# A change to a kernel

A Trainium2 kernel in Tile. Each change is traced through the code before it is run; then its result is given, and at the end why.

## The inputs

From the reference program:

~~~python
D_MODEL = 1024
BATCH = 1
SEQ = 1024
DEPTH = 2
DEC_BATCH = 8
DEC_SEQ = 16
PAST_LEN = 256
CHUNK = 64
Q_BLOCK = 128
D_POOL = D_MODEL // 2
POOL_WINDOWS = (2, 4, 8, 16)
N_POOL_GROUPS = 4
POOL_GROUP = D_POOL // N_POOL_GROUPS
POOL_HIST = max(POOL_WINDOWS) - 1
N_HEADS = 8
HEAD_DIM = 64
QK_DIM = 2 * HEAD_DIM
V_DIM = 2 * HEAD_DIM
Q_WIDTH = N_HEADS * QK_DIM
D_ATT = N_HEADS * V_DIM
ROPE_THETA = 10000.0
LN_EPS = 1e-5
RMS_EPS = 1e-5
ALPHA = (2 * DEPTH) ** 0.25
BETA = (8 * DEPTH) ** -0.25
IN_WIDTHS = (D_POOL, D_POOL, Q_WIDTH, Q_WIDTH, D_ATT, D_ATT, D_MODEL, D_MODEL)
IN_SPLITS = tuple(int(s) for s in np.cumsum(IN_WIDTHS)[:-1])
D_IN = sum(IN_WIDTHS)
kernel_name = "pool_diffattn_deepnorm_stream_step"
_drawn_inputs = setup_inputs
def setup_inputs(seed: int = 0) -> dict:
    key = jax.random.key(seed)
    ks = jax.random.split(key, 20)
    f32 = jnp.float32
    nrm = lambda k, shp: jax.random.normal(k, shp, f32)
    return {
        'x_prompt': nrm(ks[0], (BATCH, SEQ, D_MODEL)),
        'x_sample': nrm(ks[1], (DEC_BATCH, DEC_SEQ, D_MODEL)),
        'cache_k': nrm(ks[2], (DEPTH, DEC_BATCH, PAST_LEN, N_HEADS, QK_DIM)),
        'cache_v': nrm(ks[3], (DEPTH, DEC_BATCH, PAST_LEN, N_HEADS, V_DIM)),
        'state_pool': nrm(ks[4], (DEPTH, DEC_BATCH, POOL_HIST, D_POOL)),
        'ln_in_g': 1.0 + 0.02 * nrm(ks[5], (D_MODEL,)),
        'ln_in_b': 0.02 * nrm(ks[6], (D_MODEL,)),
        'w_in': nrm(ks[7], (DEPTH, D_MODEL, D_IN)) * D_MODEL ** -0.5,
        'w_pool': nrm(ks[8], (DEPTH, N_POOL_GROUPS, POOL_GROUP, POOL_GROUP)) * POOL_GROUP ** -0.5,
        'pool_scale': 1.0 + 0.02 * nrm(ks[9], (DEPTH, D_POOL)),
        'lambda_qk': 0.1 * nrm(ks[10], (DEPTH, 4, HEAD_DIM)),
        'subln_w': 1.0 + 0.02 * nrm(ks[11], (DEPTH, V_DIM)),
        'w_a': nrm(ks[12], (DEPTH, D_POOL, D_MODEL)) * (D_POOL ** -0.5) * BETA,
        'w_b': nrm(ks[13], (DEPTH, D_ATT, D_MODEL)) * (D_ATT ** -0.5) * BETA,
        'w_o': nrm(ks[14], (DEPTH, D_MODEL, D_MODEL)) * (D_MODEL ** -0.5) * BETA,
        'ln_g': 1.0 + 0.02 * nrm(ks[15], (DEPTH, D_MODEL)),
        'ln_b': 0.02 * nrm(ks[16], (DEPTH, D_MODEL)),
    }
def setup_inputs(seed=0):
    import zlib
    import numpy as np
    out = dict(_drawn_inputs(seed))
    spreads = {}
    factors = {'state_pool': 4.568,
     'ln_in_g': 2.679,
     'pool_scale': 23.392,
     'lambda_qk': 8.0,
     'subln_w': 54.395,
     'ln_in_b': 3.227}
    for name, (base, spread) in spreads.items():
        noise = np.random.default_rng([zlib.crc32(name.encode()), seed]).standard_normal(out[name].shape)
        drawn = base * np.exp(spread * noise) if base else spread * noise
        out[name] = __import__('jax').numpy.asarray(drawn.astype(out[name].dtype))
    for name, factor in factors.items():
        out[name] = (out[name] * factor).astype(out[name].dtype)
    return out
~~~

## The kernel

This version passes the check below. Parts that the changes do not touch are left out, as marked.

~~~python
import math
from contextlib import ExitStack
import numpy as np
import concourse.bass as bass
import concourse.tile as tile
from concourse import mybir
from concourse.masks import make_identity
from concourse._compat import with_exitstack
F32 = mybir.dt.float32
F32R = mybir.dt.float32r
AF = mybir.ActivationFunctionType
ALU = mybir.AluOpType
AX = mybir.AxisListType
P = 128
D = 1024
SEQ = 1024
DEPTH = 2
DB = 8
DS = 16
PAST = 256
T = SEQ + DB * DS
NT = T // P
NG = 3
GW = T // NG
H = 8
KD = D // P
HIST = 15
WINDOWS = (2, 4, 8, 16)
LN_EPS = 1e-5
RMS_EPS = 1e-5
ALPHA = (2 * DEPTH) ** 0.25
NEG = -1.0e30
# ... lines 33 to 38 stand in the diff
    nc = tc.nc
    V, S, G, PE = nc.vector, nc.scalar, nc.gpsimd, nc.tensor
    dma = nc.sync.dma_start
    const = ctx.enter_context(tc.tile_pool(name="const", bufs=1))
    small = ctx.enter_context(tc.tile_pool(name="small", bufs=3))
    xp = ctx.enter_context(tc.tile_pool(name="xp", bufs=1))
    wp = ctx.enter_context(tc.tile_pool(name="wp", bufs=1))
    dram = ctx.enter_context(tc.tile_pool(name="dram", bufs=1, space=bass.MemoryType.DRAM))
    psum = ctx.enter_context(tc.tile_pool(name="psum", bufs=1, space=bass.MemoryType.PSUM))
    def dr(name, shape):
        return dram.tile(shape, F32, tag=name, name=name)
    def bank(tag):
        return psum.tile([P, 512], F32, tag=tag, name="ps_" + tag, bufs=2 if tag == "tr" else 1)
    turn = [0]
    def ps_any():
        turn[0] += 1
        return bank(("lin", "tr", "o", "tr")[turn[0] % 4])
    def ps_two():
        return psum.tile([P, 2, 512], F32, tag="two", name="ps_two", bufs=2)
    pending = []
    def later(n, fn):
        pending.append([n, fn])
    def tick():
        due = []
        for e in pending:
            e[0] -= 1
            if e[0] <= 0:
                due.append(e)
        for e in due:
            pending.remove(e)
            e[1]()
    def flush():
        while pending:
            pending.pop(0)[1]()
    ident = const.tile([P, P], F32, name="ident")
# ... lines 74 to 81 left out
    G.memset(azt, 0.0)
    plan = []
    for l in range(DEPTH):
        for i in range(16):
            plan.append((a["wt"][l, U_Q + 2 * (i // 4) + (i % 2) + (U_K - U_Q if i % 4 >= 2 else 0)], KD, P))
        for u in range(2):
            for i in range(4):
                plan.append((a["wv"][l, u, i], 2, 512))
        for g in range(4):
            plan.append((a["wt"][l, U_PX + g], KD, P))
            plan.append((a["wt"][l, U_PG + g], KD, P))
        for d in range(KD):
            plan.append((a["wt"][l, U_GA + d], KD, P))
# ... lines 95 to 100 stand in the diff
        for u in range(2):
            for i in range(4):
                plan.append((a["wo"][l, u, i], 2, 512))
    class Weights:
        def __init__(self):
            self.staged = {}
            self.ready = {}
            self.nload = 0
            self.nsplit = 0
# ... lines 110 to 115 stand in the diff
                st = wp.tile([P, 1024], F32, tag="ws", name="ws", bufs=NS)
                dma(st[:, :k * n], src)
# ... lines 118 to 131 stand in the diff
                self.ready[i] = (hi[:, :c].rearrange("p (k n) -> p k n", k=k),
                                 lo[:, :c].rearrange("p (k n) -> p k n", k=k))
                self.nsplit += 1
                later(1, lambda: self.load(len(plan)))
        def get(self):
            i = self.nget
            self.nget += 1
# ... lines 139 to 144 stand in the diff
        wh, wl = w
        for k in range(nk):
            yield lambda k=k: (
                PE.matmul(ps, wh[:, k, :], xh[:, k, :], start=(k == 0), stop=False),
                PE.matmul(ps, wh[:, k, :], xl[:, k, :], start=False, stop=False),
                PE.matmul(ps, wl[:, k, :], xh[:, k, :], start=False, stop=(k == nk - 1)))
    def tmm(*args, **kw):
        for f in tmm_steps(*args, **kw):
            f()
    def nmm(ps, pieces, lh, ll, kp=2):
        n = len(pieces)
        for i, (wh, wl) in enumerate(pieces):
            for j in range(kp):
                k = kp * i + j
                PE.matmul(ps, lh(k), wh[:, j, :], start=(k == 0), stop=False)
                PE.matmul(ps, lh(k), wl[:, j, :], start=False, stop=False)
                PE.matmul(ps, ll(k), wh[:, j, :], start=False, stop=(k == n * kp - 1))
    def x_slot(g, which):
        return xp.tile([P, KD, GW], F32R, tag=f"x{g}{which}", name=f"x{g}{which}")
    def to_T(xn, t, xT):
        g, o = divmod(t, 3)
        if xT[0][g] is None:
            xT[0][g] = x_slot(g, "h")
            xT[1][g] = x_slot(g, "l")
        ps = ps_two()
        for b in range(2):
            for j in range(4):
                k = 4 * b + j
                PE.transpose(ps[:, b, j * P:(j + 1) * P], xn[:, k * P:(k + 1) * P], ident)
            hi = xT[0][g][:, 4 * b:4 * b + 4, o * P:(o + 1) * P]
            lo = xT[1][g][:, 4 * b:4 * b + 4, o * P:(o + 1) * P]
            src = ps[:, b, :].rearrange("p (j t) -> p j t", j=4)
            S.copy(hi, src)
            V.tensor_tensor(out=lo, in0=src, in1=hi.bitcast(F32), op=ALU.subtract)
    def ln_scale(stats):
        mv = small.tile([P, 2], F32, tag="mv", name="mv")
        V.bn_aggr(out=mv, in_=stats)
        ve = small.tile([P, 1], F32, tag="ve", name="ve")
        V.tensor_scalar(out=ve, in0=mv[:, 1:2], scalar1=LN_EPS, scalar2=None, op0=ALU.add)
# ... lines 184 to 200 stand in the diff
        return t
    x_d = [dr("x_d0", [T, D]), dr("x_d1", [T, D])]
    ctx.enter_context(tc.manual_schedule())
    def open_a1a(l):
        c = ctx.enter_context(ExitStack())
        return c, c.enter_context(tc.tile_pool(name=f"a1a_{l}", bufs=1, reuse_waits="tile"))
# ... lines 207 to 227 stand in the diff
    dma(cmask, a["cmask"])
# ... lines 229 to 259 stand in the diff
        ap_ctx, ap = opened or open_a1a(l)
        opened = None
        cos = ap.tile([P, T], F32, name="cos")
        sin = ap.tile([P, T], F32, name="sin")
        def rope_chunk(hp, kind, w1, w2, g):
            sc = (0.125, 1.0)[kind]
            c0 = g * GW
            ps = ps_two()
            p1, p2 = ps[:, 0, :GW], ps[:, 1, :GW]
            tmm(p1, w1, xh[g], xl[g])
            tmm(p2, w2, xh[g], xl[g])
            cg, sg = cos[:, c0:c0 + GW], sin[:, c0:c0 + GW]
            tt = [ap.tile([P, GW], F32, tag=f"rt{j}", name=f"rt{j}", bufs=2) for j in range(4)]
            def evac():
                for j, (pp, cc) in enumerate(((p1, cg), (p1, sg), (p2, cg), (p2, sg))):
                    V.scalar_tensor_tensor(out=tt[j], in0=pp, scalar=sc, in1=cc, op0=ALU.mult, op1=ALU.mult)
                G.tensor_tensor(out=tt[0], in0=tt[0], in1=tt[3], op=ALU.subtract)
                G.tensor_tensor(out=tt[2], in0=tt[2], in1=tt[1], op=ALU.add)
                dst = q_d if kind == 0 else kT
# ... lines 279 to 281 left out
                later(1, store)
            return evac
        def rope_pair():
            return W.get()[1], W.get()[1]
        if l == 0:
            W.fill()
        pq, pk = rope_pair(), rope_pair()
        first = True
        for g, what in ((0, "qk"), (1, "qk"), (2, "qk")):
            if l == 0:
                entry_upto(3 * g + 2)
            if first:
                dma(cos, a["cos"])
                dma(sin, a["sin"])
                first = False
            for kind, pr in ((0, pq), (1, pk)):
                ev = rope_chunk(0, kind, *pr, g)
                if g == 2:
# ... lines 300 to 308 stand in the diff
                for g in range(NG):
                    ev = rope_chunk(hp, kind, *pr, g)
                    if g == 2:
                        W.free(2)
                    ev()
                    tick()
        for u in range(2):
            pieces = [W.get()[1] for _ in range(4)]
            for t in range(NT):
                g, o = divmod(t, 3)
                ps = ps_any()
                nmm(ps, pieces, lambda k: xh[g][:, k, o * P:(o + 1) * P],
                    lambda k: xl[g][:, k, o * P:(o + 1) * P])
                if t == NT - 1:
                    W.free(4)
                vs = ap.tile([P, 512], F32, tag="vs", name="vs", bufs=2)
                S.copy(vs, ps)
                later(1, lambda t=t, u=u, vs=vs: dma(v_o[t * P:(t + 1) * P, u * 512:(u + 1) * 512], vs))
# ... lines 327 to 330 left out
        ap = ap_ctx.enter_context(tc.tile_pool(name=f"a1b_{l}", bufs=1, reuse_waits="tile"))
        lq = ap.tile([P, 4, 64], F32, tag="lq", name="lq")
        dma(lq.rearrange("p a b -> p (a b)"), a["lam"][l].to_broadcast([P, 256]))
        subc = small.tile([P, 1], F32, tag="subc", name="subc", bufs=2)
# ... lines 335 to 369 left out
        for pg in range(4):
# ... lines 371 to 392 left out
            while sh < win:
                nxt = ap.tile([P, XW], F32, tag=f"s{sh % 3}", name="sw")
                lo = 2 * sh - 1
# ... lines 396 to 400 left out
            w2 = W.get()[1]
            for g in range(NG):
                ps = ps_any()
                tmm(ps[:, :GW], w2, xh[g], xl[g])
                if g == 2:
                    W.free()
                sl = sg[:, g * GW:(g + 1) * GW]
                S.activation(out=sl, in_=ps[:, :GW], func=AF.Tanh, scale=0.5)
                V.scalar_tensor_tensor(out=sl, in0=sl, scalar=1.0, in1=ps[:, :GW], op0=ALU.add, op1=ALU.mult)
                tick()
            dma(a["o_hp"][l, pg * P:(pg + 1) * P, :], u[:, UW - HIST:UW])
            dma(a["o_hs"][l, pg * P:(pg + 1) * P], us[:, :, DS:])
            V.tensor_tensor(out=cur[:, HIST:HIST + win - 1], in0=cur[:, HIST:HIST + win - 1],
                            in1=cfix[:, pg, :win - 1], op=ALU.mult)
            V.scalar_tensor_tensor(out=pl[:, :SEQ], in0=cur[:, HIST:UW], scalar=1.0 / win, in1=u[:, HIST:UW],
                                   op0=ALU.mult, op1=ALU.subtract)
            V.scalar_tensor_tensor(out=pl[:, SEQ:].rearrange("p (b s) -> p b s", b=DB),
                                   in0=cur[:, UW:].rearrange("p (b s) -> p b s", b=DB)[:, :, HIST:],
                                   scalar=1.0 / win, in1=us[:, :, HIST:], op0=ALU.mult, op1=ALU.subtract)
            todo_pool = (pg, pl, wpl, sg)
        for d in range(KD):
            w1 = W.get()[1]
            ths = []
            for g in range(NG):
                ps = ps_any()
                tmm(ps[:, :GW], w1, xh[g], xl[g])
                if g == 2:
                    W.free()
                th = ap.tile([P, GW], F32, tag="th", name="th", bufs=4)
                S.activation(out=th, in_=ps[:, :GW], func=AF.Tanh, scale=0.5)
                ths.append(th)
                tick()
                if d == 0 and g == 1:
                    pool_mm(*todo_pool)
            w2 = W.get()[1]
            for g in range(NG):
                c = slice(g * GW, (g + 1) * GW)
                ps = ps_any()
                tmm(ps[:, :GW], w2, yah[:, :, c], yal[:, :, c], nk=4)
                if g == 2:
                    W.free()
                V.scalar_tensor_tensor(out=ths[g], in0=ths[g], scalar=1.0, in1=ps[:, :GW], op0=ALU.add, op1=ALU.mult)
                later(2, lambda d=d, c=c, m=ths[g]: dma(mt_d[d, :, 1, c], m))
                tick()
        flush()
        ap_ctx.close()
        ap_ctx = ctx.enter_context(ExitStack())
# ... lines 448 to 453 stand in the diff
                steps = list(tmm_steps(ps[:, :GW], w, xh[g], xl[g]))
                for i, f in enumerate(steps):
                    f()
                    if i in (2, 5):
                        yield
                if free:
                    W.free()
                th = ap.tile([P, GW], F32, tag="th", name="th", bufs=3)
                S.activation(out=th, in_=ps[:, :GW], func=AF.Tanh, scale=0.5)
# ... lines 463 to 472 stand in the diff
                for g in range(NG):
                    yield from unit_chunk(kind, d, w, g, g == NG - 1)
            ws = [(kind, d, W.get()[1]) for kind, d in order[-tail:]]
            for g in range(NG):
                for kind, d, w in ws:
                    yield from unit_chunk(kind, d, w, g, g == NG - 1)
                groups_done.append(g)
        groups_done = []
        heads = [dict() for _ in range(H + 1)]
        ITEMS = [0, 1, 2, 3, "d", 4, 5, 6, 7]
        def prep_load(h, m):
# ... lines 484 to 506 stand in the diff
            dma(vt, v_o[:SEQ, h * P:(h + 1) * P].rearrange("(b p) v -> p b v", p=P))
            heads[h]["vt"] = vt
        def load_dec(h):
            hd = heads[h]
            qn = ap.tile([P, P], F32, tag="qn", name="qn")
            kn = ap.tile([P, P], F32, tag="kn", name="kn")
            for hf in range(2):
                dma(qn[hf * 64:(hf + 1) * 64, :], q_d[hf, h * 64:(h + 1) * 64, SEQ:])
                dma(kn[hf * 64:(hf + 1) * 64, :], kT[hf, h * 64:(h + 1) * 64, SEQ:])
            vn = ap.tile([P, P], F32, tag="vn", name="vn")
            dma(vn, v_o[SEQ:, h * P:(h + 1) * P])
            hd["kc"] = []
            for g in range(2):
                kc = st4()
                dma(kc, a["ck"][l, h, :, 4 * g:4 * g + 4, :])
                hd["kc"].append(kc)
            hd["qkv"] = (qn, kn, vn)
# ... lines 524 to 530 left out
        def load_vc(h):
            heads[h]["vc"] = []
            for g in range(2):
                vc = st4()
                dma(vc, a["cv"][l, h, :, 4 * g:4 * g + 4, :])
                heads[h]["vc"].append(vc)
# ... lines 537 to 541 left out
        def s1_tile(h, i):
            hd = heads[h]
# ... lines 544 to 549 left out
            for m in range(2):
                qs, kh, kl = hd[m]
                s = ps_two()
                for b in range(nb):
                    PE.matmul(s[:, b, :cw], qs[:, i * P:(i + 1) * P], kh[:, b * c:b * c + cw], start=True, stop=False)
                    PE.matmul(s[:, b, :cw], qs[:, i * P:(i + 1) * P], kl[:, b * c:b * c + cw], start=False, stop=True)
                sps.append(s)
            for m in range(2):
                s = sps[m]
                V.memset(s[0:64, nb - 1, c - 64:c], NEG)
# ... lines 560 to 566 stand in the diff
                pt.append(p)
                lsum.append(ls_)
            hd["P", i] = (pt, lsum)
        def mix_tile(h, i):
            hd = heads[h]
            pt, lsum = hd["P", i]
            n = P * (i + 1)
            r2 = small.tile([P, 1], F32, tag="ar2", name="ar2")
            V.reciprocal(out=r2, in_=lsum[1])
            cc = small.tile([P, 1], F32, tag="acc", name="acc")
            V.scalar_tensor_tensor(out=cc, in0=lsum[0], scalar=nlam, in1=r2, op0=ALU.mult, op1=ALU.mult)
            V.scalar_tensor_tensor(out=pt[0][:, :n], in0=pt[1][:, :n], scalar=cc, in1=pt[0][:, :n],
                                   op0=ALU.mult, op1=ALU.add)
            V.reciprocal(out=hd["r1"][:, i:i + 1], in_=lsum[0])
        def s2a_tile(h, i):
            hd = heads[h]
            p = hd["P", i][0][0]
            ats = []
            for b0 in range(0, i + 1, 4):
                nn = min(4, i + 1 - b0)
                tr = bank("tr")
                for j in range(nn):
                    PE.transpose(tr[:, j * P:(j + 1) * P], p[:, (b0 + j) * P:(b0 + j + 1) * P], ident)
                at = ap.tile([P, 512], F32, tag="at", name="at", bufs=2)
# ... lines 591 to 594 left out
            V.tensor_copy(hd["osb"][:, i, :], o_ps)
            jk = ap.tile([P, P], F32, tag="jk", name="jk")
            S.activation(out=jk, in_=o_ps, func=AF.Square, accum_out=hd["ss"][:, i:i + 1])
        def s2b_tile(h, i):
            hd = heads[h]
            if i == 0:
                hd["osb"] = ap.tile([P, 9, P], F32, tag="osb", name="osb")
            o_ps = bank("o")[:, :P]
            for b in range(i + 1):
                PE.matmul(o_ps, hd["at"][b // 4][:, (b % 4) * P:(b % 4 + 1) * P], hd["vt"][:, b, :],
                          start=(b == 0), stop=(b == i))
            finish(hd, o_ps, i)
            del hd["P", i]
        def s1_dec(h):
            hd = heads[h]
            qn, kn, vn = hd["qkv"]
            qz = hd["qz"]
            sd = ps_two()
            for g in range(2):
                kc = hd["kc"][g]
                for j in range(4):
                    PE.matmul(sd[32 * j:32 * j + 32, g, :PAST],
                              qz[:, 4 * g + j].rearrange("p m s -> p (m s)"),
                              kc[:, j * PAST:(j + 1) * PAST], start=True, stop=True, tile_position=(0, 32 * j))
                PE.matmul(sd[:, g, PAST:PAST + P],
                          qz[:, 4 * g:4 * g + 4].rearrange("p b m s -> p (b m s)"), kn, start=True, stop=True)
            V.tensor_tensor(out=sd[:, :, PAST:PAST + P], in0=sd[:, :, PAST:PAST + P], in1=cmask, op=ALU.add)
# ... lines 622 to 628 stand in the diff
                             accum_out=dls[:, g:g + 1])
            hd["pd"] = (pdv, dls)
        def mix_dec(h):
            pdv, dls = heads[h]["pd"]
            rr = small.tile([P, 2], F32, tag="drc", name="drc")
            V.reciprocal(out=rr, in_=dls)
            V.tensor_scalar(out=rr, in0=rr, scalar1=sgn, scalar2=None, op0=ALU.mult)
            for g in range(2):
                V.tensor_scalar(out=pdv[:, g, :], in0=pdv[:, g, :], scalar1=rr[:, g:g + 1], scalar2=None,
                                op0=ALU.mult)
        def s2a_dec(h):
            pdv, _ = heads[h]["pd"]
            atl = ap.tile([P, DB * DS], F32, tag="atl", name="atl")
            heads[h]["atl"] = atl
            for g in range(2):
                tr = bank("tr")
                for j in range(3):
                    PE.transpose(tr[:, j * P:(j + 1) * P], pdv[:, g, j * P:(j + 1) * P], ident)
                tv = tr[:, :2 * P].rearrange("p (k u e m s) -> p k u e s m", k=2, u=2, e=2, m=2)
# ... lines 648 to 654 left out
        def s2b_dec(h):
# ... lines 656 to 658 left out
            for uu in range(4):
                PE.matmul(o_ps[32 * uu:32 * uu + 32, :], atl[:, 32 * uu:32 * uu + 32], vn, start=True, stop=False,
                          tile_position=(0, 32 * uu))
            for k in range(2):
                for e in range(2):
                    for uu in range(4):
                        g, u = divmod(uu, 2)
                        vcv = hd["vc"][g].rearrange("p (j k v) -> p j k v", j=4, k=2)
                        PE.matmul(o_ps[32 * uu:32 * uu + 32, :],
# ... lines 668 to 670 left out
        def post_a(h):
            hd = heads[h]
            r1, ss, osb = hd["r1"], hd["ss"], hd["osb"]
            f = small.tile([P, 9], F32, tag="wv_", name="wv_", bufs=2)
            V.tensor_tensor(out=f, in0=r1, in1=r1, op=ALU.mult)
            V.tensor_tensor(out=f, in0=f, in1=ss, op=ALU.mult)
            V.tensor_scalar(out=f, in0=f, scalar1=1.0 / P, scalar2=RMS_EPS, op0=ALU.mult, op1=ALU.add)
# ... lines 678 to 706 stand in the diff
                if x is not None:
                    h, i = x
                    s2a_dec(h) if i == "d" else s2a_tile(h, i)
            def s2b(x):
                if x is None:
# ... lines 712 to 784 stand in the diff
        b_ctx = bc_ctx.enter_context(ExitStack())
# ... lines 786 to 810 stand in the diff
        c_ctx = bc_ctx.enter_context(ExitStack())
        ap = c_ctx.enter_context(tc.tile_pool(name=f"c_{l}", bufs=1, reuse_waits="tile"))
        last = l == DEPTH - 1
# ... lines 814 to 828 stand in the diff
            if n < len(cs):
                u, t = cs[n]
                out = []
                for kk in range(2):
                    h_ = ap.tile([P, 4, P], F32R, tag="mh", name="mh", bufs=3)
                    l_ = ap.tile([P, 4, P], F32R, tag="ml", name="ml", bufs=2)
                    src = mg[:, 4 * kk:4 * kk + 4, t * P:(t + 1) * P]
                    S.mul(h_, src, 0.5)
                    V.scalar_tensor_tensor(out=l_, in0=src, scalar=0.5, in1=h_.bitcast(F32),
                                           op0=ALU.mult, op1=ALU.subtract)
# ... lines 839 to 850 stand in the diff
                pieces = [W.get()[1] for _ in range(4)]
            ps = ps_any()
            mm = ms.pop(n)
            nmm(ps, pieces, lambda k: mm[k // 4][0][:, k % 4, :], lambda k: mm[k // 4][1][:, k % 4, :])
# ... lines 855 to 860 stand in the diff
            z_load(n + 2)
# ... lines 862 to 878 stand in the diff
    def cols(c0, n):
        return w_in[..., c0:c0 + n]
    def tiles(w):
        n = w.shape[-1] // P
        return w.reshape(DEPTH, KD, P, n, P).transpose(0, 3, 2, 1, 4)
    def rope_tiles(w):
        w = w.reshape(DEPTH, KD, P, 4, 2, 2, 2, 32)
        return w.transpose(0, 3, 6, 2, 1, 4, 5, 7).reshape(DEPTH, 8, P, KD, P)
# ... lines 887 to 893 left out
    r["x_prompt"] = f(inp["x_prompt"]).reshape(SEQ, D)
    r["x_sample"] = f(inp["x_sample"]).reshape(DB * DS, D)
# ... lines 896 to 904 left out
    st = np.asarray(inp["state_pool"]).reshape(DEPTH, DB, HIST, 4, P)
# ... lines 906 to 972 left out
~~~

## The check

Each version is built for the chip and then run in the instruction-level simulator with its race detector on. The run must end, and the outputs must be finite and agree with the reference within bounds. A version can fail by a data race, a semaphore race, a deadlock, NaN or inf, wrong values, a read of memory that it has not written, or a refusal by the build. The simulator fills memory that was never written with NaN and refuses most reads of bytes that still belong to an earlier tile. Tile gives a tile its slot at its first write; tiles of one tag take their slots in the order in which the code first writes them, while other ready work may be reordered; a deadlock over slots is found when the kernel is built.

## Change 1, to the kernel above

~~~diff
--- before.py
+++ after.py
@@ -33,6 +33,7 @@
 U_PX, U_PG, U_Q, U_K, U_GA, U_GB, U_AG = 0, 4, 8, 16, 24, 32, 40
 NU = 48
 NB = 6
+NW = 4
 NS = 2
 @with_exitstack
 def trunk(ctx, tc, a):
@@ -95,6 +96,7 @@
             plan.append((a["wa"][l, d], 4, P))
         for d in range(KD):
             plan.append((a["wt"][l, U_AG + d], KD, P))
+        for d in range(KD):
             plan.append((a["wt"][l, U_GB + d], KD, P))
         for d in range(KD):
             plan.append((a["wb"][l, d], KD, P))
@@ -110,6 +112,8 @@
             self.nfree = 0
             self.nget = 0
             self.lo_engine = V
+            self.live = []
+            self.limit = NB
         def load(self, upto):
             while self.nload < min(upto, len(plan), self.nsplit + NS):
                 src, k, n = plan[self.nload]
@@ -118,14 +122,20 @@
                 self.staged[self.nload] = st
                 self.nload += 1
         def fill(self):
-            while self.nsplit < min(len(plan), self.nfree + NB):
+            while self.nsplit < min(len(plan), self.nfree + self.limit):
                 i = self.nsplit
                 self.load(i + 1)
                 _, k, n = plan[i]
                 c = k * n
                 st = self.staged.pop(i)
-                hi = wp.tile([P, 1024], F32R, tag="wh", name="wh", bufs=NB)
-                lo = wp.tile([P, 1024], F32R, tag="wl", name="wl", bufs=NB)
+                if self.live.count(0) < NW:
+                    self.live.append(0)
+                    hi = wp.tile([P, 1024], F32R, tag="wh", name="wh", bufs=NW)
+                    lo = wp.tile([P, 1024], F32R, tag="wl", name="wl", bufs=NW)
+                else:
+                    self.live.append(1)
+                    hi = wp.tile([P, 1024], F32R, tag="fx", name="fx", bufs=2 * (NB - NW))
+                    lo = wp.tile([P, 1024], F32R, tag="fx", name="fx", bufs=2 * (NB - NW))
                 S.copy(hi[:, :c], st[:, :c])
                 self.lo_engine.tensor_tensor(out=lo[:, :c], in0=st[:, :c], in1=hi[:, :c].bitcast(F32),
                                              op=ALU.subtract)
@@ -139,6 +149,7 @@
             return i, self.ready.pop(i)
         def free(self, n=1):
             self.nfree += n
+            del self.live[:n]
             self.fill()
     W = Weights()
     def tmm_steps(ps, w, xh, xl, nk=KD):
@@ -184,17 +195,18 @@
         rs = small.tile([P, 1], F32, tag="rs", name="rs")
         G.tensor_tensor(out=rs, in0=ve, in1=mhalf[:, 0:1], op=ALU.pow)
         return mv, rs
-    def ln_norm(halves, mv, rs, gt, bt, pool, mul_eng):
+    def ln_norm(halves, mv, rs, pool, bufs):
         nm = small.tile([P, 1], F32, tag="nm", name="nm")
         V.scalar_tensor_tensor(out=nm, in0=mv[:, 0:1], scalar=-1.0, in1=rs, op0=ALU.mult, op1=ALU.mult)
-        xn = pool.tile([P, D], F32, tag="xn", name="xn", bufs=2)
+        xn = pool.tile([P, D], F32, tag="xn", name="xn", bufs=bufs)
         for b in range(2):
             S.activation(out=xn[:, b * 512:(b + 1) * 512], in_=halves[b], func=AF.Identity, bias=nm, scale=rs)
+        return xn
+    def ln_affine(xn, gt, bt, eng):
         for b in range(2):
             c = slice(b * 512, (b + 1) * 512)
-            mul_eng.tensor_tensor(out=xn[:, c], in0=xn[:, c], in1=gt[:, c], op=ALU.mult)
+            eng[b].tensor_tensor(out=xn[:, c], in0=xn[:, c], in1=gt[:, c], op=ALU.mult)
             G.tensor_tensor(out=xn[:, c], in0=xn[:, c], in1=bt[:, c], op=ALU.add)
-        return xn
     def bcast(pool, src, tag):
         t = pool.tile([P, D], F32, tag=tag, name=tag)
         dma(t, src.to_broadcast([P, D]))
@@ -207,21 +219,14 @@
     opened = open_a1a(0)
     xT = ([None] * NG, [None] * NG)
     entry = ctx.enter_context(ExitStack())
-    ep = entry.enter_context(tc.tile_pool(name="entry", bufs=1, reuse_waits="tile"))
-    e_x = {}
+    ep = entry.enter_context(tc.tile_pool(name="entry", bufs=1, side="right", reuse_waits="tile"))
+    e_x, e_mv, e_xn = {}, {}, {}
     def e_load(t):
-        x = ep.tile([P, D], F32, tag="x", name="x", bufs=3)
-        dma(x, a["x_prompt"][t * P:(t + 1) * P, :] if t < SEQ // P else a["x_sample"])
-        e_x[t] = x
-    def e_stats(t):
-        x = e_x[t]
-        st = small.tile([P, 2, 6], F32, tag="st", name="st")
-        for b in range(2):
-            V.bn_stats(out=st[:, b, :], in_=x[:, b * 512:(b + 1) * 512])
-        return ln_scale(st)
-    e_load(0)
-    e_load(1)
-    e_load(2)
+        if t < NT:
+            e_x[t] = ep.tile([P, D], F32, tag="x", name="x", bufs=3)
+            dma(e_x[t], a["x_prompt"][t * P:(t + 1) * P, :] if t < SEQ // P else a["x_sample"])
+    for t in range(3):
+        e_load(t)
     gt = bcast(ep, a["ln_in_g"], "gt")
     bt = bcast(ep, a["ln_in_b"], "bt")
     W.load(NS)
@@ -229,31 +234,42 @@
     dma(bdm, a["bdm"])
     dma(sab, a["sab"])
     dma(cfix, a["cfix"])
-    e_mv, e_xn = {}, {}
+    def e_stats(t):
+        x = e_x[t]
+        st = small.tile([P, 2, 6], F32, tag="st", name="st")
+        for b in range(2):
+            V.bn_stats(out=st[:, b, :], in_=x[:, b * 512:(b + 1) * 512])
+        e_mv[t] = ln_scale(st)
+    def e_norm(t):
+        x = e_x[t]
+        e_xn[t] = ln_norm([x[:, :512], x[:, 512:]], *e_mv.pop(t), ep, 3)
+        e_load(t + 3)
+    def e_affine(t):
+        ln_affine(e_xn[t], gt, bt, (V, V))
+        later(1, lambda: dma(x_d[0][t * P:(t + 1) * P, :], e_xn[t]))
     def entry_steps():
-        for t in range(NT + 2):
-            if t < NT:
-                e_mv[t] = e_stats(t)
-            if 1 <= t <= NT:
-                u = t - 1
-                x = e_x[u]
-                e_xn[u] = ln_norm([x[:, :512], x[:, 512:]], *e_mv.pop(u), gt, bt, ep, V)
-                dma(x_d[0][u * P:(u + 1) * P, :], e_xn[u])
-                if u + 3 < NT:
-                    e_load(u + 3)
-            if t >= 2:
-                to_T(e_xn.pop(t - 2), t - 2, xT)
-            yield t - 2
+        for n in range(NT + 3):
+            if n < NT:
+                e_stats(n)
+            if 0 <= n - 1 < NT:
+                e_norm(n - 1)
+            if 0 <= n - 2 < NT:
+                e_affine(n - 2)
+            if n >= 3:
+                to_T(e_xn[n - 3], n - 3, xT)
+                yield n - 3
     estep = entry_steps()
     def entry_upto(t):
         for r in estep:
             if r >= t:
                 break
+    tail = None
     for l in range(DEPTH):
         lam_init = 0.8 - 0.6 * math.exp(-0.3 * l)
         q_d = dr(f"q_d{l}", [2, 512, T])
         mt_d = dr(f"mt_d{l}", [KD, P, 2, T])
-        yg_d = dr(f"yg_d{l}", [H, P, 2, T])
+        g_d = dr(f"g_d{l}", [H, P, T])
+        y_d = dr(f"y_d{l}", [H, P, T])
         kT = a["o_k"][l]
         v_o = a["o_v"][l]
         xh, xl = xT
@@ -300,9 +316,11 @@
                     W.free(2)
                 ev()
                 tick()
+        flush()
         if l == 0:
-            flush()
             entry.close()
+        else:
+            tail.close()
         for hp in range(1, H // 2):
             for kind in range(2):
                 pr = rope_pair()
@@ -448,6 +466,8 @@
         ap = ap_ctx.enter_context(tc.tile_pool(name=f"a2_{l}", bufs=1, reuse_waits="tile"))
         def st4():
             return ap.tile([P, 1024], F32, tag="st4", name="st4", bufs=2)
+        def fx():
+            return wp.tile([P, 1024], F32, tag="fx", name="fx", bufs=2 * (NB - NW))
         def filler():
             def unit_chunk(kind, d, w, g, free):
                 ps = bank("lin")
@@ -463,10 +483,10 @@
                 c = slice(g * GW, (g + 1) * GW)
                 if kind == 0:
                     V.scalar_tensor_tensor(out=th, in0=th, scalar=1.0, in1=ps[:, :GW], op0=ALU.add, op1=ALU.mult)
-                dst = yg_d[d, :, 1, c] if kind == 0 else mt_d[d, :, 0, c]
+                dst = g_d[d, :, c] if kind == 0 else mt_d[d, :, 0, c]
                 later(2, lambda: dma(dst, th))
                 yield
-            order = [(k, d) for d in range(H) for k in range(2)]
+            order = [(k, d) for k in range(2) for d in range(H)]
             tail = 3
             for kind, d in order[:-tail]:
                 w = W.get()[1]
@@ -484,23 +504,23 @@
             r0 = h * 64 + m * 32
             out = []
             for kind in range(2):
-                stg = st4()
+                stg = fx()
                 src = q_d if kind == 0 else kT
                 for dup in range(2):
                     for hf in range(2):
                         o = dup * 64 + hf * 32
                         dma(stg[o:o + 32, :], src[hf, r0:r0 + 32, :SEQ])
                 out.append(stg)
-            heads[h]["stg"] = out
+            heads[h]["stg", m] = out
         def prep_split(h, m):
-            sq, sk = heads[h].pop("stg")
+            sq, sk = heads[h].pop(("stg", m))
             qs = ap.tile([P, SEQ], F32R, tag=f"qs{m}", name="qs")
             S.copy(qs, sq)
             V.tensor_tensor(out=qs[64:, :], in0=sq[64:, :], in1=qs[64:, :].bitcast(F32), op=ALU.subtract)
             kh = ap.tile([P, SEQ], F32R, tag=f"kh{m}", name="kh")
             S.copy(kh, sk)
             kl = ap.tile([P, SEQ], F32R, tag=f"kl{m}", name="kl")
-            V.tensor_tensor(out=kl, in0=sk, in1=kh.bitcast(F32), op=ALU.subtract)
+            G.tensor_tensor(out=kl, in0=sk, in1=kh.bitcast(F32), op=ALU.subtract)
             heads[h][m] = (qs, kh, kl)
         def load_v(h):
             vt = ap.tile([P, 8, P], F32, tag="vt", name="vt", bufs=2)
@@ -560,7 +580,7 @@
                 sv = s[:, 0:nb, 0:c]
                 nm = small.tile([P, 1], F32, tag="anm", name="anm", bufs=4)
                 V.tensor_reduce(out=nm, in_=sv, axis=AX.XY, op=ALU.max, negate=True)
-                p = ap.tile([P, 1024], F32, tag="p", name="p", bufs=4)
+                p = ap.tile([P, 1024], F32, tag="p", name="p", bufs=3)
                 ls_ = small.tile([P, 1], F32, tag="als", name="als", bufs=4)
                 S.activation(out=p[:, :n].rearrange("p (b c) -> p b c", b=nb), in_=sv, func=AF.Exp,
                              bias=nm, accum_out=ls_)
@@ -622,7 +642,7 @@
             dnm = small.tile([P, 2], F32, tag="dnm", name="dnm")
             V.tensor_reduce(out=dnm, in_=sd[:, :, :PAST + P], axis=AX.X, op=ALU.max, negate=True)
             dls = small.tile([P, 2], F32, tag="dls", name="dls")
-            pd = ap.tile([P, 1024], F32, tag="p", name="p", bufs=4)
+            pd = ap.tile([P, 1024], F32, tag="p", name="p", bufs=3)
             pdv = pd[:, :768].rearrange("p (g c) -> p g c", g=2)
             for g in range(2):
                 S.activation(out=pdv[:, g, :], in_=sd[:, g, :PAST + P], func=AF.Exp, bias=dnm[:, g:g + 1],
@@ -678,29 +698,46 @@
             G.tensor_tensor(out=f, in0=f, in1=mhalf[:, :9], op=ALU.pow)
             G.tensor_tensor(out=f, in0=f, in1=r1, op=ALU.mult)
             G.tensor_tensor(out=osb, in0=osb, in1=f.unsqueeze(2).to_broadcast([P, 9, P]), op=ALU.mult)
-        def post_b(h):
+        def post_b(h, direct=False):
             osb = heads[h]["osb"]
-            for b0 in range(0, 9, 3):
+            gsb = heads[h]["gsb"]
+            for g in range(NG):
+                c = slice(g * GW, (g + 1) * GW)
                 tr = bank("tr")
                 for j in range(3):
-                    PE.transpose(tr[:, j * P:(j + 1) * P], osb[:, b0 + j, :], ident)
+                    PE.transpose(tr[:, j * P:(j + 1) * P], osb[:, 3 * g + j, :], ident)
                 ysb = ap.tile([P, GW], F32, tag="th", name="ysb", bufs=3)
-                S.activation(out=ysb, in_=tr[:, :GW], func=AF.Copy, scale=subc)
-                later(1, lambda b0=b0, ysb=ysb: dma(yg_d[h, :, 0, b0 * P:(b0 + 3) * P], ysb))
+                V.scalar_tensor_tensor(out=ysb, in0=tr[:, :GW], scalar=subc, in1=gsb[:, c], op0=ALU.mult,
+                                       op1=ALU.mult)
+                if direct:
+                    y_hilo(h, g, ysb)
+                else:
+                    later(2, lambda c=c, ysb=ysb: dma(y_d[h, :, c], ysb))
         yh, yl = [None] * NG, [None] * NG
-        def y_load(h, g):
-            t = st4()
-            c = slice(g * GW, (g + 1) * GW)
-            tv = t[:, :2 * GW].rearrange("p (a t) -> p a t", a=2)
-            dma(tv, yg_d[h, :, :, c])
-            return tv
-        def y_split(h, g, tv):
+        yst = {}
+        def g_load(h):
+            t = ap.tile([P, T], F32, tag="gsb", name="gsb")
+            dma(t, g_d[h])
+            heads[h]["gsb"] = t
+        def y_load(h, n, g):
+            t = fx()
+            tv = t[:, :n * GW].rearrange("p (a t) -> p a t", a=n)
+            dma(tv, y_d[h:h + n, :, g * GW:(g + 1) * GW].rearrange("h p t -> p h t"))
+            yst[h, g] = (tv, n)
+        def y_hilo(h, g, src, n=1):
             if yh[g] is None:
                 yh[g] = x_slot(g, "h")
                 yl[g] = x_slot(g, "l")
-            G.tensor_tensor(out=tv[:, 0], in0=tv[:, 0], in1=tv[:, 1], op=ALU.mult)
-            S.copy(yh[g][:, h, :], tv[:, 0])
-            V.tensor_tensor(out=yl[g][:, h, :], in0=tv[:, 0], in1=yh[g][:, h, :].bitcast(F32), op=ALU.subtract)
+            hi, lo = yh[g][:, h:h + n, :], yl[g][:, h:h + n, :]
+            if n == 1:
+                hi, lo = yh[g][:, h, :], yl[g][:, h, :]
+            S.copy(hi, src)
+            V.tensor_tensor(out=lo, in0=src, in1=hi.bitcast(F32), op=ALU.subtract)
+        def y_split(h, g):
+            tv, n = yst.pop((h, g))
+            y_hilo(h, g, tv, n) if n > 1 else y_hilo(h, g, tv[:, 0])
+        SUBS = {0: 1, 1: 1, 2: 1, 3: 2, "d": 2, 4: 2, 5: 2, 6: 3, 7: 4}
+        posted = []
         def attention():
             prev = None
             def s2a(x):
@@ -712,73 +749,104 @@
                     return
                 h, i = x
                 s2b_dec(h) if i == "d" else s2b_tile(h, i)
-                if i == "d" and h + 1 < H:
-                    prep_load(h + 1, 0)
-            prep_load(0, 0)
+            def prep(h):
+                for m in range(2):
+                    prep_load(h, m)
+            prep(0)
             load_v(0)
+            yield
             yield
             prep_split(0, 0)
             yield
-            prep_load(0, 1)
+            prep_split(0, 1)
             yield
             yield
-            prep_split(0, 1)
-            yield
+            load_dec(0)
             for h in range(H):
                 start_head(h)
                 for n, i in enumerate(ITEMS):
+                    s2a(prev)
                     if i == "d":
                         mk_qz(h)
                         s1_dec(h)
-                        load_vc(h)
                     else:
                         s1_tile(h, i)
-                    if n == 0:
-                        load_dec(h)
-                    if n == 6 and h + 1 < H:
-                        load_v(h + 1)
-                    if n == 8 and h + 1 < H:
+                    if i == 7 and h + 1 < H:
                         prep_split(h + 1, 0)
                     yield
                     if n == 1 and h > 0:
                         post_b(h - 1)
-                    if n == 8 and h + 1 < H:
-                        prep_load(h + 1, 1)
-                    s2a(prev)
-                    yield
+                        posted.append(h - 1)
                     s2b(prev)
                     mix_dec(h) if i == "d" else mix_tile(h, i)
                     prev = (h, i)
-                yield
-                s2a(prev)
-                yield
-                s2b(prev)
-                prev = None
-                post_a(h)
-                if h + 1 < H:
-                    prep_split(h + 1, 1)
-                yield
+                    if n == 0 and h > 0:
+                        post_a(h - 1)
+                        g_load(h - 1)
+                    if i == 1 and h + 1 < H:
+                        prep_load(h + 1, 0)
+                        prep_load(h + 1, 1)
+                    if i == 2:
+                        load_vc(h)
+                    if i == 4 and h + 1 < H:
+                        load_v(h + 1)
+                        load_dec(h + 1)
+                    if i == 7 and h + 1 < H:
+                        prep_split(h + 1, 1)
+                    for _ in range(SUBS[i] - 1):
+                        yield
+            s2a(prev)
             yield
-            post_b(H - 1)
+            s2b(prev)
+            post_a(H - 1)
+            g_load(H - 1)
+        ytodo = [(hn, g) for g in range(NG) for hn in ((0, 2), (2, 2), (4, 2), (6, 1))]
+        ylive = []
+        def y_step():
+            if ylive and ylive[0][2] <= 0:
+                h, g, _ = ylive.pop(0)
+                y_split(h, g)
+            for e in ylive:
+                e[2] -= 1
+            if ytodo and len(ylive) < 3:
+                (h, n), g = ytodo[0]
+                if g in groups_done and h + n - 1 in posted and len(posted) >= H - 1:
+                    ytodo.pop(0)
+                    y_load(h, n, g)
+                    ylive.append([h, g, 2])
         fil = filler()
         att = attention()
         W.lo_engine = G
+        W.limit = NW
         for _ in att:
-            if next(fil, 0) == 0:
-                pass
+            next(fil, None)
             tick()
+            y_step()
         for _ in fil:
             tick()
+            y_step()
+        W.lo_engine = V
+        W.limit = NB
+        while ytodo or ylive:
+            tick()
+            y_step()
+        w0 = W.get()[1]
+        bps = [ps_two(), ps_two()]
+        part = []
+        for g in range(NG):
+            ps = bps[g // 2][:, g % 2, :GW]
+            st = list(tmm_steps(ps, w0, yh[g], yl[g]))
+            for f in st[:KD - 1]:
+                f()
+            part.append((ps, st[KD - 1]))
+            if g == 1:
+                post_b(H - 1, direct=True)
         flush()
-        W.lo_engine = V
-        ys = [(h, g) for g in range(NG) for h in range(H)]
-        tvs = {}
-        for n in range(len(ys) + 2):
-            if n < len(ys):
-                tvs[n] = y_load(*ys[n])
-            if n >= 2:
-                y_split(*ys[n - 2], tvs.pop(n - 2))
         ap_ctx.close()
+        tail = ctx.enter_context(ExitStack())
+        cp = tail.enter_context(tc.tile_pool(name=f"cp_{l}", bufs=1, side="right", reuse_waits="tile"))
+        zb = cp.tile([P, 3, 512], F32, name="zb")
+        stats = cp.tile([P, NT, 2, 6], F32, name="stats")
         bc_ctx = ctx.enter_context(ExitStack())
         bp = bc_ctx.enter_context(tc.tile_pool(name=f"bc_{l}", bufs=1, reuse_waits="tile"))
         mg = bp.tile([P, KD, T], F32, name="mg")
@@ -786,25 +854,29 @@
         ap = b_ctx.enter_context(tc.tile_pool(name=f"b_{l}", bufs=1, reuse_waits="tile"))
         chunks = [(d, g) for d in range(KD) for g in range(NG)]
         gates = {}
-        def g_load(n):
+        def g_load_(n):
             if n < len(chunks):
                 d, g = chunks[n]
-                t = ap.tile([P, 2, GW], F32, tag="mt", name="mt", bufs=4)
+                t = ap.tile([P, 2, GW], F32, tag="mt", name="mt", bufs=3)
                 dma(t, mt_d[d, :, :, g * GW:(g + 1) * GW])
                 gates[n] = t
         for n in range(3):
-            g_load(n)
+            g_load_(n)
         for n, (d, g) in enumerate(chunks):
-            if g == 0:
-                w = W.get()[1]
-            ps = ps_any()
-            tmm(ps[:, :GW], w, yh[g], yl[g])
+            if d == 0:
+                ps, f = part[g]
+                f()
+            else:
+                if g == 0:
+                    w = W.get()[1]
+                ps = ps_any()[:, :GW]
+                tmm(ps, w, yh[g], yl[g])
             if g == 2:
                 W.free()
             t = gates.pop(n)
-            V.scalar_tensor_tensor(out=t[:, 0], in0=t[:, 0], scalar=1.0, in1=ps[:, :GW], op0=ALU.add, op1=ALU.mult)
+            V.scalar_tensor_tensor(out=t[:, 0], in0=t[:, 0], scalar=1.0, in1=ps, op0=ALU.add, op1=ALU.mult)
             G.tensor_tensor(out=mg[:, d, g * GW:(g + 1) * GW], in0=t[:, 0], in1=t[:, 1], op=ALU.add)
-            g_load(n + 3)
+            later(1, lambda n=n: g_load_(n + 3))
             tick()
         flush()
         b_ctx.close()
@@ -814,15 +886,13 @@
         xT = ([None] * NG, [None] * NG)
         dst = a["o_y"] if last else x_d[1]
         za = xp.tile([P, 6, 512], F32, tag="x2h", name="za")
-        zb = ap.tile([P, 3, 512], F32, name="zb")
-        stats = ap.tile([P, NT, 2, 6], F32, name="stats")
         cs = [(u, t) for u in range(2) for t in range(NT)]
         zs, ms, mvs, xns = {}, {}, {}, {}
         def z_load(n):
             if n < len(cs):
                 u, t = cs[n]
                 z = (za[:, t, :] if t < 6 else zb[:, t - 6, :]) if u == 0 else \
-                    ap.tile([P, 512], F32, tag="z1", name="z1", bufs=2)
+                    cp.tile([P, 512], F32, tag="z1", name="z1", bufs=2)
                 dma(z, x_d[l][t * P:(t + 1) * P, u * 512:(u + 1) * 512])
                 zs[u, t] = z
         def m_split(n):
@@ -839,12 +909,17 @@
                     out.append((h_, l_))
                 ms[n] = out
         def norm_step(t):
-            xns[t] = ln_norm([zs.pop((0, t)), zs.pop((1, t))], *mvs.pop(t), gt, bt, ap, G)
+            xns[t] = ln_norm([zs.pop((0, t)), zs.pop((1, t))], *mvs.pop(t), cp, 2)
+        def affine_step(t):
+            ln_affine(xns[t], gt, bt, (V, G))
             later(1, lambda: dma(dst[t * P:(t + 1) * P, :], xns[t]))
+        def t_step(t):
+            if not last:
+                to_T(xns[t], t, xT)
         z_load(0)
         z_load(1)
-        gt = bcast(ap, a["ln_g"][l], "gt")
-        bt = bcast(ap, a["ln_b"][l], "bt")
+        gt = bcast(cp, a["ln_g"][l], "gt")
+        bt = bcast(cp, a["ln_b"][l], "bt")
         m_split(0)
         for n, (u, t) in enumerate(cs):
             if t == 0:
@@ -855,6 +930,8 @@
             if t == NT - 1:
                 W.free(4)
             m_split(n + 1)
+            if u == 1 and t >= 1:
+                norm_step(t - 1)
             z = zs[u, t]
             V.scalar_tensor_tensor(out=z, in0=z, scalar=ALPHA, in1=ps, op0=ALU.mult, op1=ALU.add)
             V.bn_stats(out=stats[:, t, u, :], in_=z)
@@ -862,17 +939,22 @@
             if u == 1:
                 mvs[t] = ln_scale(stats[:, t])
                 if t >= 1:
-                    norm_step(t - 1)
-                if t >= 2 and not last:
-                    to_T(xns[t - 2], t - 2, xT)
+                    affine_step(t - 1)
+                if t >= 2:
+                    t_step(t - 2)
             tick()
         norm_step(NT - 1)
-        if not last:
-            to_T(xns[NT - 2], NT - 2, xT)
-            to_T(xns[NT - 1], NT - 1, xT)
-        flush()
-        c_ctx.close()
-        bc_ctx.close()
+        affine_step(NT - 1)
+        t_step(NT - 2)
+        if last:
+            flush()
+            c_ctx.close()
+            bc_ctx.close()
+            tail.close()
+        else:
+            c_ctx.close()
+            bc_ctx.close()
+            later(1, lambda t_step=t_step: t_step(NT - 1))
 def _layout(inp):
     f = np.ascontiguousarray
     w_in = np.asarray(inp["w_in"]).reshape(DEPTH, KD, P, 7168)
~~~

### Trace

1. Hunks, in order:
   - `NW = 4`. The plan now lists all AG units, then all GB units.
   - Weights get `live` and `limit`. Tags `wh`/`wl` drop to 4 slots, and new tag `fx` has 2*(6-4) = 4 slots of [P,1024].
   - `ln_norm` splits into `ln_norm` and `ln_affine`.
   - The entry pool moves to the right side. `xn` has 3 slots and `x` has 3. The `x_d[0]` store becomes `later(1, ...)`.
   - DRAM `yg_d` splits into `g_d` and `y_d`. A `flush()` and `tail.close()` follow the first rope pair.
   - Filler order is kind-major. `stg` comes from `fx`, `kl` goes to G, and `p` has 3 slots.
   - `post_b` multiplies by `gsb`. `y_load`/`y_split` are stepped inside attention, which is re-staged.
   - B starts early in two `two` tiles. Pool `cp` holds `zb`, `stats`, `z1`, `xn`, `gt` and `bt`. The last `to_T` of layer 0 is deferred.

2. Plan order. The filler uses `for k in range(2) for d in range(H)`, and the plan now has 8 AG then 8 GB. `get()` counts in the same order, so contents match. Closed.

3. Weight slots, first trips. `fill` at start gives `live` = [0,0,0,0,1,1]. `free(2)` yields [0,0,1,1,0,0], then [1,1,0,0,0,0], then [0,0,0,0,1,1]. Units 4, 5, 10, 11, 16 and 17 sit in `fx`, each with hi and lo, so 4 slots at most. The bookkeeping alone does not overrun.

4. Weight slots, later. After 16 rope units, `live` for 16..21 is [1,1,0,0,0,0]. The first `free(4)` leaves [0,0] and adds 0,0,1,1. The second leaves [1,1] and adds four zeros. The 24 units that follow are printed with single frees, except the px one, which is left out. If it is single too, the pattern repeats every 6, and at unit 48 `live` is [1,1,0,0,0,0]. AG units 0 and 1 then hold all four `fx` slots as attention starts.

5. Do the first `stg` tiles find a slot? `prep(0)` takes four `fx` tiles before any filler step. Unit 48 is released only after its third chunk, about nine `next(fil)` calls later. `prep_split(0, 0)` comes after two calls, and its `S.copy(qs, sq)` precedes the filler's `S.activation(out=th...)` of chunk 0. Chunk 1 needs the single `lin` bank, which that activation must empty. On in-order queues this closes a ring: DMA of `stg`, S copy, S activation, PE chunk 1, release of unit 48. It leans on the unseen px free, so an earlier place is worth checking.

6. Entry, traced by n. `entry_upto(2)` is called before any rope chunk and runs `entry_steps` until `yield n - 3` gives 2, so n = 0..5 with no `tick()` between. At n = 2, `e_affine(0)` only appends `lambda: dma(x_d[0]..., e_xn[0])` to `pending`. At n = 3 and n = 4 the stores of tiles 1 and 2 are appended as well.

7. Which `xn` slots are used? `e_norm(0)`, `(1)` and `(2)` at n = 1, 2, 3 take the three. `e_norm(3)` at n = 4 needs a fourth tile, hence tile 0's slot. `to_T(e_xn[0])` at n = 3 has been written, but the store of `e_xn[0]` has not: it is emitted by the first `tick()` after `rope_chunk(0, 0, ..., 0)`. A release depends on every accessor, so the first write of xn 3 must wait for a DMA written later in the code.

8. Can that DMA run ahead? It is on the sync queue. Before it in code order comes `e_load(6)`, issued at the end of `e_norm(3)`. `x` has 3 slots, so x 6 takes the slot of x 3, which is free only after `e_norm(3)`'s two `S.activation` reads of x 3. Those activations write xn 3 and wait for the store of xn 0. The store stands behind `e_load(6)` on the same queue. The ring is S activation(3), store 0, `e_load(6)`, S activation(3). `ctx.enter_context(tc.manual_schedule())` is entered before this code, so queues are taken to keep the written order. The ring has no exit then.

9. Could the lambda use another tile, or could an earlier tick exist? `t` is a parameter of `e_affine`, so it names tile 0. `fill` and `load` contain no tick, and `W.fill()` precedes `entry_upto`. The old entry issued this store at once, before `e_load`. The ring stands. The Trainium skill's "Big Picture" page gives each engine its own instruction stream with semaphores between them, so nothing else relieves it.

10. Remaining places, briefly. `g_load(h-1)` comes after about 5+18h filler calls, and AG unit h-1 finishes at 9h, so its `g_d` store is already issued. `p` with 3 slots: `s2a(prev)` now precedes `s1_tile`, so the previous pair is read out in time. `osb`: `post_b(h-1)` at n = 1 precedes `s2b((h,0))`, which takes the new tile.

11. `y_load` of head 6 waits until fewer than three loads are live, by which time the `later(2)` store of `y_d` has been issued. In B, `part` holds k = 0..6 in three different banks, and head 7 is written by `post_b(H - 1, direct=True)` and the heads before by `y_split` (the early groups stop before k = 7). The Trainium skill's PSUM page makes `first_mm` clear one bank only, so these groups do not disturb each other.

12. G now subtracts `kl` from SBUF operands only, so the skill's ban on GpSimd in PSUM is not touched. The deferred `t_step(NT - 1)` fires at layer 1's first tick, before group 2 is read and before `last`, `xns` or `xT` change. `tail = 3` is local to `filler`, so `tail.close()` sees the stack.

13. Weighing. The entry ring of steps 6 to 8 is met first and follows from printed lines if written order holds on each queue. The `fx` ring of step 5 would come next. Both are slot waits that no later instruction can satisfy, and the build searches for such cycles. The one escape is a scheduler that moves ready stores ahead. The forecast is a deadlock.

Verdict before the run: it deadlocks (chance of passing: 13 in 100).

### Result

The version deadlocked.

~~~text
DeadlockException: Deadlock detected!
Tile x_245 (needed by I-246, InstDMACopy from kernel.py::227) is waiting for a slot of tag 'x' (without tag= or offset=, a tile's tag is its name) of pool 'entry' (bufs=3); all of that tag's slots are held by x_174, x_190, x_210.
Tile xn_242 (needed by I-243, InstActivation from kernel.py::203) is waiting for a slot of tag 'xn' (without tag= or offset=, a tile's tag is its name) of pool 'entry' (bufs=3); all of that tag's slots are held by xn_171, xn_187, xn_207.
If the tiles on a line above must be live at the same time, raise bufs= for their tag or give some of them another tag.
  line 1040, in kernel: with tile.TileContext(nc) as tc:
~~~

## Trying a fix

Steps 6 to 8: x_245 (I-246) is `e_load(6)` and xn_242 (I-243) tile 3's norm; xn_171 awaits its postponed store. Same slip: step 5's `fx` tiles, and `load_vc` at item 2, whose `st4` slots await `s1_dec` while `ysb` stores stand behind it.

~~~diff
--- before.py
+++ after.py
@@ -247,5 +247,5 @@
     def e_affine(t):
         ln_affine(e_xn[t], gt, bt, (V, V))
-        later(1, lambda: dma(x_d[0][t * P:(t + 1) * P, :], e_xn[t]))
+        dma(x_d[0][t * P:(t + 1) * P, :], e_xn[t])
     def entry_steps():
         for n in range(NT + 3):
@@ -437,4 +437,5 @@
                                    scalar=1.0 / win, in1=us[:, :, HIST:], op0=ALU.mult, op1=ALU.subtract)
             todo_pool = (pg, pl, wpl, sg)
+        W.limit = NW
         for d in range(KD):
             w1 = W.get()[1]
@@ -787,5 +788,5 @@
                         prep_load(h + 1, 0)
                         prep_load(h + 1, 1)
-                    if i == 2:
+                    if i == "d":
                         load_vc(h)
                     if i == 4 and h + 1 < H:
~~~

Each entry store now precedes the norm that needs its slot and the load that waits for that norm. Limiting weights to `NW` before the 16 gate units drains `fx` before `prep(0)`. `load_vc` follows `s1_dec`, so `ysb` stores no longer stand behind a later PE step; `s2b_dec` still reads `vc` afterwards. No tile is added, so space is unchanged. Left-out lines and the deferred `t_step` may hide another fault. Chance of passing: 77 in 100.

The patched version passed the check.

The run confirms that the three hunks together build and give right values in the simulator; the patched version was not run on a chip. The patch cures the fault. It gives up the deferred entry store, the early `load_vc` and two weights in flight from the gate loop until attention, where change 1 already sets `W.limit = NW` itself. The `fx` and `load_vc` hunks were not tested alone, and the `fx` one leans on the left-out px free. The entry store could also stand just before `to_T`.

## Why change 1 failed

The rule comes from the code and the message: the last accessor of a slot must not stand, on an in-order queue, behind that slot's next user or behind an instruction that waits for it, directly or through others. `tc.manual_schedule()` keeps the written order. Before the change, `entry_steps` issued the `x_d[0]` store straight after `ln_norm` and ahead of `e_load(u + 3)`, so it never stood behind a load that waited for a later activation.

On a chip. The build stops while the instructions are being ordered, so no program exists and nothing reaches a chip.

The trace in hindsight. The forecast was right. Step 8 decided it, with the slot count of step 7, and both hold. The result settles the condition in step 13, "if written order holds on each queue", for the entry ring.

Steps 4 and 5 rest partly on the px unit's free, which is left out. With single frees the recount agrees, but that second ring was never seen in a run.

Step 10 did not look at `load_vc`. From head 1 on, `post_b` puts three `ysb` tiles into the `th` slots after filler call 18h+7, `load_vc` is written after call 18h+8, and a chunk ends in call 18h+9, just before the `ysb` stores are emitted. By this count a ring through `s1_dec` was likely too; no run tested it alone.

To carry over. When a store is deferred with `later`, count the tiles of its tag that are taken before the `tick()` that emits it against the tag's `bufs`. Then check whether any instruction written before the store on the same queue waits, directly or through others, for the instruction that needs the stored tile's slot.
